# A change to a kernel

A Trainium2 kernel in raw Bass. Each change is traced through the code before it is run; then its result is given, and at the end why.

## The inputs

From the reference program:

~~~python
D_MODEL = 1024
BATCH = 1
SEQ = 1024
DEPTH = 1
HEAD_DIM = 64
ATTN_HEADS = 8
ATTN_W = ATTN_HEADS * HEAD_DIM
CONV_W = 256
MEM_HEADS = 4
MEM_W = MEM_HEADS * HEAD_DIM
MIX_W = ATTN_W + CONV_W + MEM_W
N_MEM = 256
DILATED_PATTERNS = ((128, 1), (512, 4), (2048, 16))
ROPE_THETA = 500000.0
ROT_DIM = HEAD_DIM // 4
CONV_K = 31
FFN_CONV_K = 3
D_FF = 2816
IN_COLS = 3 * ATTN_W + 2 * CONV_W + MEM_W
SPLITS = (ATTN_W, 2 * ATTN_W, 3 * ATTN_W, 3 * ATTN_W + 2 * CONV_W)
NORM_EPS = 1e-6
NEG_INF = -1e30
GRID_W = 64
CTX_LEN = 256
ROPE_THETA_2 = 10000.0
F32 = jnp.float32
A_HEADS = 4
A_QK = HEAD_DIM
A_V = 2 * HEAD_DIM
A_QBLOCK = 128
B_HEADS = 4
B_DK = HEAD_DIM // 2
B_DV = HEAD_DIM
B_GATE_RANK = 16
B_GATE_TAU = 16.0
B_CHUNK = 64
C_HEADS = 4
C_DH = HEAD_DIM
NA_ROWS = 8
NA_COLS = 16
A_WIDTH = A_HEADS * A_V
B_WIDTH = B_HEADS * B_DV
C_WIDTH = C_HEADS * C_DH
MIX_WIDTH = A_WIDTH + B_WIDTH + C_WIDTH
IN_WIDTH = sum(IN_SIZES)
N_GROUPS = 4
EXPERTS_PER_GROUP = 8
TOP_K = 2
def setup_inputs(seed=0):
    out = dict(first_inputs(seed))
    for name, value in second_inputs(seed + 1).items():
        if name != "x":
            out[name + "_2"] = value
    return out
def setup_inputs(seed=0):
    import zlib
    import numpy as np
    out = dict(_drawn_inputs(seed))
    spreads = {}
    factors = {'mix_norm_g': 5.757,
     'mem_norm_g': 8.0,
     'q_norm_g': 8.0,
     'k_norm_g': 8.0,
     'mq_norm_g': 8.0,
     'mk_norm_g': 8.0,
     'conv_dw_b': 4.134,
     'conv_ln_g': 5.199,
     'conv_ln_b': 6.263,
     'ffn_norm_g': 3.53,
     'ffn_dw_b': 3.458,
     'b_mod_2': 2.802,
     'norm1_g_2': 8.0,
     'norm2_g_2': 5.651,
     'diff_lambda_2': 4.728,
     'diff_sub_g_2': 43.133,
     'gla_w_decay_2': 3.892,
     'gla_b_decay_2': 8.0,
     'gla_norm_g_2': 8.0,
     'na_rel_bias_2': 64.0,
     'b_router_group_2': 8.0,
     'b_router_expert_2': 27.761,
     'final_g_2': 8.823}
    for name, (base, spread) in spreads.items():
        noise = np.random.default_rng([zlib.crc32(name.encode()), seed]).standard_normal(out[name].shape)
        drawn = base * np.exp(spread * noise) if base else spread * noise
        out[name] = jnp.asarray(drawn.astype(out[name].dtype))
    for name, factor in factors.items():
        out[name] = (out[name] * factor).astype(out[name].dtype)
    return out
~~~

## The kernel

This version passes the check below. Parts that the changes do not touch are left out, as marked.

~~~python
from contextlib import ExitStack
import numpy as np
import concourse.bass as bass
from concourse import mybir
F32 = mybir.dt.float32
I32 = mybir.dt.int32
U32 = mybir.dt.uint32
U8 = mybir.dt.uint8
ACT = mybir.ActivationFunctionType
ALU = mybir.AluOpType
AX = mybir.AxisListType
P = 128
T = 1024
# ... lines 14 to 16 left out
NCTX = 256
FF = 2816
KF = FF // P
BANK = 512
EPS = 1e-6
NEG = -1e30
SCALE = 64.0 ** -0.5
class Phase:
    def __init__(self, nc, tag):
        self.nc, self.tag, self.ctx, self.sems = nc, tag, ExitStack(), []
# ... lines 27 to 32 left out
    def sb(self, name, shape, dt=F32):
        return self.ctx.enter_context(self.nc.sbuf_tensor(f"{self.tag}_{name}", shape, dt))
    def ps(self, name, shape, dt=F32):
        return self.ctx.enter_context(self.nc.psum_tensor(f"{self.tag}_{name}", shape, dt))
    def sem(self, name):
        self.sems.append(self.nc.alloc_semaphore(f"{self.tag}_{name}"))
        return self.sems[-1]
class Steps:
    def __init__(self, eng, sem):
        self.eng, self.sem, self.n, self.i, self.k = eng, sem, 0, None, 0
# ... lines 43 to 47 left out
    def done(self, ins):
        ins.then_inc(self.sem, 1)
        if self.i is None:
            self.n += 1
            self.eng.wait_ge(self.sem, self.n)
        else:
            self.k += 1
            self.eng.wait_ge(self.sem, self.i * self.per + (self.n + self.k))
def chunks(n, size=BANK):
    return [(a, min(size, n - a)) for a in range(0, n, size)]
# ... lines 58 to 62 left out
    def __init__(self, nc, sb, tag, w_dram, K, count, first=0):
        self.dram, self.K, self.count, self.first = w_dram, K, count, first
        self.R = 4 if K <= KD else 2
# ... lines 66 to 70 left out
    def start(self, sp):
        for u in range(min(self.R, self.count)):
            self.load(sp, 0, u)
class Loads:
    def __init__(self, copies, weights=None):
        self.copies, self.weights = copies, weights
    def start(self, sp):
        if self.weights:
            self.weights.start(sp)
        for dst, src, sem in self.copies:
            sp.dma_start(dst, src).then_inc(sem, 16)
def head_norm(nc, tag, cst, x, gain, blk=64, eps_rows=None, gate=None, ahead=None):
    tiles = x.shape[1]
    per = P // blk
    window = cst[f"window{blk}"]
    at_ = (window.shape[1] - per) // 2
    with Phase(nc, tag) as ph:
        sq = ph.sb("sq", [P, 2, T])
        rows = ph.sb("rows", [P, tiles, TT, per])
# ... lines 90 to 98 left out
        with nc.Block() as block:
            if ahead:
                @block.sync
                def _(sp):
                    ahead.start(sp)
# ... lines 104 to 139 left out
            def _(dve):
# ... lines 141 to 149 left out
                def widen(i):
                    dve.wait_ge(rooted, i + 1)
                    V.reciprocal(flat(rows, i), flat(rows, i)).then_inc(inverted, 1)
# ... lines 153 to 155 left out
                    V.tensor_copy(wide[:, i % 2, :].rearrange("p (t h n) -> p t h n", t=TT, h=per), rows[:, i].unsqueeze(
                        3).broadcast_to([P, TT, per, blk])).then_inc(widened, 1)
# ... lines 158 to 169 left out
                    if i:
                        widen(i - 1)
                    if i >= 2:
                        finish(i - 2)
# ... lines 174 to 191 stand in the diff
        groups = [[(u, x) for u in range(2) for x in range(seen)]]
    else:
        groups = [[(u, x) for x in range(a, min(a + 4, seen))] for u in range(2) for a in range(0, seen, 4)]
    ng = len(groups)
    heads = 1 if diff is not None else 2
    with Phase(nc, tag) as ph:
        if scratch is None:
            prob = ph.sb("prob", [P, NP, 2, NS])
        else:
# ... lines 201 to 207 stand in the diff
        mixing = ph.sb("mixing", [P, I, 2])
        if packed:
            s_ps = ph.ps("s_ps", [P, 5, BANK])[:].rearrange("p a n -> p (a n)").rearrange("p (s u n) -> p s u n", s=1, u=2)
        else:
            s_ps = ph.ps("s_ps", [P, SB, 2, wide])
        x_ps = ph.ps("x_ps", [P, 3 if packed else 4, BANK])
# ... lines 214 to 260 stand in the diff
                            pe.wait_ge(half_done, i + 1)
                        mm = nc.tensor.matmul(s_ps[:, i % SB, u, o:o + w], q[r, m, t * P:(t + 1) * P],
                                              keys[s][0][r, m, a:a + w], start=True, stop=True)
                        if packed and u == 0 and o == T:
                            mm.then_inc(half_done, 1)
                    mm.then_inc(s_ready, 1)
                def turn(i):
                    for g, group in enumerate(groups):
                        j = i * ng + g
                        if g == 0 or (diff is None and group[0][0] != groups[g - 1][0][0]):
                            pe.wait_ge(d_ready, i + 1 if diff is not None else 2 * i + group[-1][0] + 1)
                        if j >= 2:
                            pe.wait_ge(t_free, j - 1)
# ... lines 274 to 276 left out
                        mm.then_inc(t_ready, 1)
                def values(j, part=0, of=1):
                    m = j // 2
                    if part == 0:
# ... lines 281 to 303 stand in the diff
                scores(1)
                for i in range(I):
                    if i + 2 < I:
                        scores(i + 2)
                    if PT == 2 and i >= 4:
                        values(i // 4 - 1, i % 4, 4)
                        turn(i)
                        continue
                    if i % 4 == 0 and i:
                        values(i // 4 - 1)
                    turn(i)
# ... lines 315 to 323 stand in the diff
                    nc.scalar.activation(p, p, ACT.Exp, bias=negm[:, i, u:u + 1], scale=-1.0,
                                         accum_out=den[:, i, u:u + 1]).then_inc(p_ready, 1)
                def keep(i, g):
                    t, j = i % tiles, i * ng + g
# ... lines 328 to 346 stand in the diff
                    for g in range(ng):
                        keep(i, g)
            @block.vector
            def _(dve):
                st = Steps(dve, step)
                V = nc.vector
                def top(i, u):
                    m, t = i // tiles, i % tiles
                    if u == 0:
                        dve.wait_ge(s_ready, i + 1)
                        if i >= NP:
# ... lines 358 to 368 stand in the diff
                    if diff is None:
                        for u in range(2):
                            dve.wait_ge(p_ready, 2 * i + u + 1)
                            st.done(V.reciprocal(mixing[:, i, u:u + 1], den[:, i, u:u + 1]))
                            V.tensor_scalar(prob[:, a, u, :], prob[:, a, u, :], mixing[:, i, u:u + 1], None,
                                            ALU.mult).then_inc(d_ready, 1)
                    else:
                        dve.wait_ge(p_ready, 2 * i + 2)
# ... lines 377 to 379 left out
                        V.scalar_tensor_tensor(out=prob[:, a, 0, :], in0=prob[:, a, 1, :], scalar=mixing[:, i, 1:2],
                                               in1=prob[:, a, 0, :], op0=ALU.mult, op1=ALU.add).then_inc(d_ready, 1)
                def result(j):
                    dve.wait_ge(o_ready, j + 1)
                    V.tensor_copy(out[:, j // 2, j % 2 * BANK:j % 2 * BANK + BANK], o_banks[j % PO]).then_inc(o_free, 1)
# ... lines 385 to 397 left out
def dilated_attention(nc, cst, pairs, q, k, v, vc, vc_in, bias, bias_in):
    out = q
    tiles = T // P
    I = pairs * tiles
    NP, PT = 3, 2
    parts = ([("class", c, x) for x in range(2) for c in range(4)] + [("near", t, t % tiles) for t in range(5)])
    with Phase(nc, "a1") as ph:
        prob = ph.sb("prob", [P, NP, 2, 4 * P])
        probT = ph.sb("probT", [P, PT, 2, 4, 4 * P])
        ends = ph.sb("ends", [P, pairs, P])
        negm, den, mixing = (ph.sb(s, [P, I, 2]) for s in ("negm", "den", "mixing"))
        s_ps = ph.ps("s_ps", [P, 2, 2, BANK])
        t_ps = ph.ps("t_ps", [P, 2, BANK])
        o_ps = ph.ps("o_ps", [P, 2, BANK])
        joined, s_ready, max_ready, p_ready, scaled = (ph.sem(s) for s in (
            "joined", "s_ready", "max_ready", "p_ready", "scaled"))
        t_ready, t_free, o_ready, o_free, step = (ph.sem(s) for s in ("t_ready", "t_free", "o_ready", "o_free", "step"))
# ... lines 415 to 419 left out
        with nc.Block() as block:
# ... lines 421 to 486 left out
                def exps(i, u):
                    act.wait_ge(max_ready, 2 * i + u + 1)
                    p = prob[:, i % NP, u, :]
                    nc.scalar.activation(p, p, ACT.Exp, bias=negm[:, i, u:u + 1], scale=-1.0,
                                         accum_out=den[:, i, u:u + 1]).then_inc(p_ready, 1)
                def keep(i, u):
                    if i % 4 == 0 and i // 4 >= PT and u == 0:
                        act.wait_ge(o_ready, i // 4 - PT + 1)
                    act.wait_ge(t_ready, 2 * i + u + 1)
                    nc.scalar.activation(probT[:, i // 4 % PT, u, i % 4, :], t_ps[:, u, :], ACT.Copy).then_inc(t_free, 1)
# ... lines 497 to 507 left out
            def _(dve):
# ... lines 509 to 523 left out
                def scale(i):
                    for u in range(2):
                        dve.wait_ge(p_ready, 2 * i + u + 1)
                        st.done(V.reciprocal(mixing[:, i, u:u + 1], den[:, i, u:u + 1]))
                        p = prob[:, i % NP, u, :]
                        V.tensor_scalar(p, p, mixing[:, i, u:u + 1], None, ALU.mult).then_inc(scaled, 1)
                def result(j):
                    m, half = j // 2, j % 2
                    dve.wait_ge(o_ready, j + 1)
# ... lines 533 to 540 left out
                    ins.then_inc(o_free, 1)
                dve.wait_ge(bias_in, 16)
# ... lines 543 to 545 left out
                for i in range(I):
                    scale(i)
                    if i + 2 < I:
                        top(i + 2, 0)
                        top(i + 2, 1)
# ... lines 551 to 579 stand in the diff
    tiles = [("p", c) for c in order] + [("km", 0), ("km", 1), ("vm", 0), ("vm", 1)] + [("v", t) for t in range(TT)]
    J = {name: j for j, name in enumerate(tiles)}
    wide_items = ["rstd", "mean", "q0", "mrstd", "var", "q1", "q2", "q3", "k0", "k1", "k2", "k3", "m0", "m1", "km"]
    S_no = {name: j for j, name in enumerate(wide_items)}
# ... lines 584 to 586 left out
    with Phase(nc, tag) as ph:
        R = 3
# ... lines 589 to 601 left out
        heads = ph.sb("heads", [40, 8, 64])
        cos, sin = ph.sb("cos", [P, T]), ph.sb("sin", [P, T])
        acc = ph.ps("acc", [P, 2, T])
        S = ph.ps("S", [P, T])
        M = ph.ps("M", [P, T])
        posi = proj[:, 10, :].bitcast(I32)
        ang, turns, red = proj[:, 11, :], proj[:, 12, :], proj[:, 13, :]
        window, most = cst["window64"], 18
# ... lines 610 to 617 left out
        x_squared, sum_added, scaled, tile_done, dve_kept, act_kept, S_ready, S_free, M_ready, M_free = (ph.sem(s) for s in (
            "x_squared", "sum_added", "scaled", "tile_done", "dve_kept", "act_kept", "S_ready", "S_free", "M_ready", "M_free"))
# ... lines 620 to 622 left out
        squared, summed, rooted, inverted, heads_ready, step = (ph.sem(s) for s in (
            "squared", "summed", "rooted", "inverted", "heads_ready", "step"))
# ... lines 625 to 919 left out
                def keep(j):
                    kind, c = tiles[j]
                    dve.wait_ge(tile_done, j + 1)
                    if kind == "p":
                        V.tensor_tensor(proj[:, c, :], acc[:, j % 2, :], rstd[:], ALU.mult).then_inc(dve_kept, 1)
                    else:
                        V.tensor_tensor(km[:, c, :], acc[:, j % 2, 0:NMEM], mrstd[:], ALU.mult).then_inc(dve_kept, 1)
# ... lines 927 to 1000 left out
                    ins = V.tensor_copy(heads[g:g + 8], cst["ident"][g:g + 8, g:g + 8].unsqueeze(2).broadcast_to([8, 8, 64]))
# ... lines 1002 to 1004 left out
                V.tensor_tensor(diag[:], cst["ident"].unsqueeze(1).broadcast_to([P, TT, P]),
                                tok[:].unsqueeze(2).broadcast_to([P, TT, P]), ALU.mult).then_inc(tok_ready, 1)
# ... lines 1007 to 1037 left out
                V.tensor_tensor(diag[:, 0:2, :], cst["ident"].unsqueeze(1).broadcast_to([P, 2, P]),
                                mtok[:].unsqueeze(2).broadcast_to([P, 2, P]), ALU.mult).then_inc(mtok_ready, 1)
# ... lines 1040 to 1085 left out
        low = V[:, KF * P:KF * P + 4 * T].rearrange("p (k t) -> p k t", k=4)
# ... lines 1087 to 1108 left out
        done, dve_kept, act_kept, scaled, squared, sum_added, tok_ready, tok_inverted, rstd_ready, step = (ph.sem(s) for s in (
            "done", "dve_kept", "act_kept", "scaled", "squared", "sum_added", "tok_ready", "tok_inverted", "rstd_ready", "step"))
# ... lines 1111 to 1118 left out
        def slot(x):
            return ring[:, pos[x] % 4, :]
# ... lines 1121 to 1264 left out
                V_.tensor_tensor(diag, cst["ident"].unsqueeze(1).broadcast_to([P, TT, P]),
                                 tok[:].unsqueeze(2).broadcast_to([P, TT, P]), ALU.mult).then_inc(tok_inverted, 1)
# ... lines 1267 to 1329 left out
    pairs = [(10, 11), (0, 1), (2, 3), (4, 5), (12, 13), (14, 15), (6, 16)]
    M = len(pairs)
    order = [8, 9] + [c for pair in pairs for c in pair] + [LOW]
    rows = [(0, t) for t in range(TR)] + [(1, t) for t in (TT, TT + 1)] + [(1, t) for t in range(TT)]
# ... lines 1334 to 1343 left out
    def place(c):
        return {8: 0, 9: 1, LOW: 0}[c] if c in (8, 9, LOW) else next(
            2 * ((m + 1) % 2) + pair.index(c) for m, pair in enumerate(pairs) if c in pair)
# ... lines 1347 to 1350 left out
        early = ph.sb("early", [P, 4, T])
# ... lines 1352 to 1364 left out
        spare = hidden[:, KF - 1, BANK:T]
# ... lines 1366 to 1374 left out
        d_ready = [down_ready, ph.sem("d_ready1")]
# ... lines 1376 to 1380 left out
        done, dve_kept, act_kept, c_done, multiplied, summed, squared, sum_added, step = (ph.sem(s) for s in (
            "done", "dve_kept", "act_kept", "c_done", "multiplied", "summed", "squared", "sum_added", "step"))
        prod_done, sum_kept, tsum_ready, wsum_ready = (ph.sem(s) for s in ("prod_done", "sum_kept", "tsum_ready", "wsum_ready"))
        tok_ready, tok_root, tok_inverted, spread, scaled, normed = (ph.sem(s) for s in (
            "tok_ready", "tok_root", "tok_inverted", "spread", "scaled", "normed"))
# ... lines 1386 to 1691 left out
                    V_.tensor_tensor(diag[:, 4 * x:4 * x + 4, :], cst["ident"].unsqueeze(1).broadcast_to([P, 4, P]),
                                     t.unsqueeze(2).broadcast_to([P, 4, P]), ALU.mult).then_inc(tok_inverted, 1)
# ... lines 1694 to 1760 left out
                    def of(j):
                        dve.wait_ge(prod_done, pos["s", m, j] + 1)
                        return bank(("s", m, j))
# ... lines 1764 to 1773 left out
                def turn(y):
                    c = turned[y]
                    dve.wait_ge(swapped[y % 2], 16 * 8 * (y // 2 + 1))
                    V_.tensor_tensor(pr[:, c, :], pr[:, c, :], cos, ALU.mult)
                    st.done(V_.tensor_tensor(partner[:, y % 2, :], partner[:, y % 2, :], sin, ALU.mult))
                    st.done(V_.tensor_tensor(pr[:, c, :], pr[:, c, :], partner[:, y % 2, :], ALU.add))
                    dve.sem_inc(swap_free, 1)
# ... lines 1781 to 1785 left out
                V_.tensor_tensor(cdiag, cst["ident"].unsqueeze(1).broadcast_to([P, 2, P]),
                                 ctok[:].unsqueeze(2).broadcast_to([P, 2, P]), ALU.mult).then_inc(tok_inverted, 1)
# ... lines 1788 to 1804 left out
        step, prod_ready, sum_ready, exp_ready, ready = (ph.sem(s) for s in (
            "step", "prod_ready", "sum_ready", "exp_ready", "ready"))
        with nc.Block() as block:
            @block.scalar
            def _(act):
                act.wait_ge(sum_ready, 1)
                nc.scalar.activation(lam[:], sum_ps[:], ACT.Exp).then_inc(exp_ready, 1)
            @block.tensor
            def _(pe):
                pe.wait_ge(prod_ready, 1)
                nc.tensor.matmul(sum_ps[:], cst["ones"], lam[:], start=True, stop=True).then_inc(sum_ready, 1)
# ... lines 1816 to 1821 left out
                nc.vector.tensor_scalar(sub_g, vecs["sub_g"], 0.8, None, ALU.mult)
# ... lines 1823 to 1830 left out
TT = T // P
# ... lines 1832 to 1839 left out
    C = T // P
    N = len(GLA_HALVES)
    chunk = "p (c t) -> p c t"
    q, k, kc = pr[:, 14, :], pr[:, 6, :], pc[:, 6, :]
    low, low_c = pr[:, 7, :], pc[:, 7, :]
# ... lines 1845 to 1849 left out
        pairs = [V[:, x * 2 * T:(x + 1) * 2 * T].rearrange("p (a t) -> p a t", a=2) for x in range(3)]
# ... lines 1851 to 1856 left out
        S = ph.sb("S", [P, 2, C, 4 * 64])
# ... lines 1858 to 1861 left out
        ps = ph.ps("ps", [P, 8, BANK])
# ... lines 1863 to 1869 left out
        place = (0, 1, 2, 3, 0, 2, 3, 0)
# ... lines 1871 to 1874 left out
        z_ready, read, log_ready, step, own = (ph.sem(s) for s in ("z_ready", "read", "log_ready", "step", "own"))
        scaled, args, powers, weighed, keys_ready, turned, kT_ready, decays, qe_ready = (ph.sem(s) for s in (
            "scaled", "args", "powers", "weighed", "keys_ready", "turned", "kT_ready", "decays", "qe_ready"))
# ... lines 1878 to 2375 left out
            def _(pool):
                pool.wait_ge(ids_kept, 1)
                for u in range(NR):
                    pool.wait_ge(row_stored[u], 16 * len(range(u, TT, NR)))
                pool.indirect_dma_start(xb[0:BR, 0, :], None, h2_dram,
                                        bass.IndirectOffsetOnAxis(ap=r["ids"][0:BR, 0:1], axis=0)).then_inc(x_ready[0], 16)
# ... lines 2382 to 2567 left out
                def turn(i, u):
                    pe.wait_ge(x_ready[u], i * 16 + 16)
                    pe.wait_ge(xT_ready, i * 2 + (u + 1))
                    for k in range(KD):
                        mm = nc.tensor.transpose(x_ps[:, k, 0:BR], xb[0:BR, u, k * P:(k + 1) * P], cst["ident"][0:BR, 0:BR])
                    mm.then_inc(turned, 1)
# ... lines 2574 to 2700 left out
def combine(nc, tag, cst, r, y_dram, h, out):
    NF, NX, NS = 3, 3, 4
    with Phase(nc, tag) as ph:
# ... lines 2704 to 2714 left out
        with nc.Block() as block:
            @block.gpsimd
            def _(pool):
                for t in range(TT):
                    if t >= NF:
                        pool.wait_ge(mixed, t - NF + 1)
                    for a in range(2):
                        pool.indirect_dma_start(f[:, t % NF, a, :], None, y_dram,
                                                bass.IndirectOffsetOnAxis(ap=r["slot"][:, a, t:t + 1], axis=0)
                                                ).then_inc(got[t % NF], 16)
# ... lines 2725 to 2775 left out
            def _(act):
                for t in range(TT):
                    act.wait_ge(mixed, t + 1)
                    nc.scalar.activation(sq[:], x[:, t % NX, :], ACT.Square, accum_out=ss[:, t:t + 1]).then_inc(squared, 1)
                    act.wait_ge(squared, t + 1)
                    nc.scalar.activation(rms[:, t:t + 1], ss[:, t:t + 1], ACT.Sqrt, bias=cst["eps"],
                                         scale=1.0 / D).then_inc(rooted, 1)
            @block.sync
            def _(sp):
                for t in range(TT):
                    sp.wait_ge(finished, t + 1)
                    sp.dma_start(out[t * P:(t + 1) * P, :], x[:, t % NX, :]).then_inc(stored[t % NX], 16)
                for u in range(NX):
                    sp.wait_ge(stored[u], 16 * len(range(u, TT, NX)))
def second_block(nc, din, cst, vecs, h, mod, neg_lam, sub_g, pr, pc, v2, vr, o2_first):
    with ExitStack() as ctx:
# ... lines 2792 to 2810 stand in the diff
            return outer.enter_context(nc.sbuf_tensor(name, shape, dt))
        h2_dram = nc.dram_tensor("h2_dram", (T, D), F32).ap()
        slot, gates = keep("slot", [P, 2, TT], I32), keep("gates", [P, 2, TT])
        blk, ids = keep("blk", [P, NB], I32), keep("ids", [P, NBI], I32)
        count, first_expert = keep("count", [P, 2], I32), keep("first_expert", [P, 1], I32)
        g4, top = keep("g4", [P, TT, 4]), keep("top", [P, TT])
# ... lines 2817 to 2820 left out
        u_ready = [nc.alloc_semaphore("u_ready0"), nc.alloc_semaphore("u_ready1")]
        x_ready = [nc.alloc_semaphore("x_ready0"), nc.alloc_semaphore("x_ready1")]
        with nc.sbuf_tensor("wb", [P, KD, 2 * P], F32) as wb:
# ... lines 2824 to 2831 left out
def constants():
# ... lines 2833 to 2843 left out
    near = logs((abs(near_keys - 64 - (4 * r + c)) <= 64).astype(int))
# ... lines 2845 to 2847 left out
    far_wrap = strided(4 * (near_keys - (240 + r) % 256))
    dilated = np.concatenate([near, far, near_wrap, far_wrap], axis=1)
    t = np.arange(T)
    inv2 = (np.float32(10000.0) ** (-np.arange(16, dtype=f) / np.float32(16))).astype(f)
# ... lines 2852 to 2867 stand in the diff
             "before": before, "freq": freq, "eps": np.full((P, 1), EPS, f), "one": np.ones((P, 1), f), "zero": np.zeros((P, 1), f),
             "heads32": np.kron(np.eye(4), np.ones((32, 1))).astype(f),
# ... lines 2870 to 2876 stand in the diff
        def sb(name, shape, dt=F32):
            return ctx.enter_context(nc.sbuf_tensor(name, shape, dt))
        width = sum(a.shape[1] for a in small.values())
# ... lines 2880 to 2890 left out
        y_dram = nc.dram_tensor("y_dram", (NB * BR, T), F32).ap()
        h_dram = nc.dram_tensor("h_dram", (P, KD, T), F32).ap()
        y_filled, x_back, h_back, down_ready = (nc.alloc_semaphore(x) for x in ("y_filled", "x_back", "h_back", "down_ready"))
# ... lines 2894 to 2896 left out
        with ExitStack() as stack:
            def inner(name, shape, dt=F32):
                return stack.enter_context(nc.sbuf_tensor(name, shape, dt))
# ... lines 2900 to 2907 left out
            with nc.sbuf_tensor("dil", [P, 1216], F32) as dil, nc.sbuf_tensor("vc", [P, 4, 2, BANK], F32) as vc, \
# ... lines 2909 to 2911 left out
                    def _(sp):
                        sp.dma_start(dil[:], din["dilated"]).then_inc(dil_in, 16)
                        for s in range(4):
                            for c in range(4):
                                sp.dma_start(vc[32 * s:32 * s + 32, c], v[c:P:4, s:TT:4, :]).then_inc(vc_in, 16)
                        sp.dma_start(y_dram.rearrange("(b p) n -> p b n", p=P),
                                     din["cos2"].unsqueeze(1).to_broadcast([P, NB * BR // P, T])).then_inc(y_filled, 16)
# ... lines 2919 to 2980 left out
def more(x, d, v, tables, col, wtiles, wrows):
# ... lines 2982 to 2994 left out
    for i in range(2):
        dec[16 * i:16 * i + 16, i] = x["gla_w_decay_2"][0, i]
    d["w_dec"] = np.concatenate([dec] * 4, axis=0)
# ... lines 2998 to 3008 stand in the diff
    lam[0:64] = x["diff_lambda_2"][0].T
    d["final_row"] = x["final_g_2"]
    d["c"] = np.concatenate([x["c_2"][0], x["c_ctx_2"]])
# ... lines 3012 to 3017 left out
def kernel(**inputs):
# ... lines 3019 to 3022 left out
    din = {k: nc.dram_tensor(f"in_{k}", a.shape, mybir.dt.from_np(a.dtype), kind="ExternalInput").ap()
# ... lines 3024 to 3029 left out
~~~

## The check

Each version is built for the chip and then run in the instruction-level simulator with its race detector on. The run must end, and the outputs must be finite and agree with the reference within bounds. A version can fail by a data race, a semaphore race, a deadlock, NaN or inf, wrong values, a read of memory that it has not written, or a refusal by the build. The simulator fills memory that was never written with NaN and refuses most reads of bytes that still belong to an earlier tile.

## Change 1, to the kernel above

~~~diff
--- before.py
+++ after.py
@@ -174,18 +174,17 @@
                 widen(tiles - 1)
                 for i in range(max(tiles - 2, 0), tiles):
                     finish(i)
-def attention(nc, tag, cst, pairs, q, keys, v, KT, bias=None, diff=None, window=None, scratch=None, ahead=None, scale_q=False):
+def attention(nc, tag, cst, pairs, q, keys, v, KT, diff=None, scratch=None, ahead=None):
     out = q
     tiles = T // P
     I = pairs * tiles
     nk = sum(n for _, n in keys)
-    seen = KT if window is None else len(window[0])
+    seen = KT
     NS = seen * P
     wide = -(-NS // BANK) * BANK
     SB = 2 if wide == BANK else 1
     NP = 3
     packed = diff is not None
-    slots = seen if window is None else seen + 1
     if diff is not None:
         groups = [[(0, x) for x in range(a, min(a + 4, seen))] for a in range(0, seen, 4)]
     elif seen <= 2:
@@ -201,7 +200,7 @@
             spare = scratch[:].rearrange("p a b -> p (a b)")
             prob = spare[:, 0:NP * 2 * NS].rearrange("p (a u n) -> p a u n", a=NP, u=2)
         PT = 2 if diff is not None else 1
-        probT = ph.sb("probT", [P, PT, heads, slots, BANK])
+        probT = ph.sb("probT", [P, PT, heads, seen, BANK])
         probT = [probT[:, b] for b in range(PT)]
         negm = ph.sb("negm", [P, I, 2])
         den = diff[1] if diff is not None else ph.sb("den", [P, I, 2])
@@ -214,47 +213,25 @@
         t_banks = [x_ps[:, 0, :], x_ps[:, 1, :]]
         o_banks = [x_ps[:, 2, :]] if packed else [x_ps[:, 2, :], x_ps[:, 3, :]]
         PO = len(o_banks)
-        scaled_q, s_ready, max_ready, p_ready, d_ready = (ph.sem(s) for s in (
-            "scaled_q", "s_ready", "max_ready", "p_ready", "d_ready"))
+        s_ready, max_ready, p_ready, d_ready = (ph.sem(s) for s in ("s_ready", "max_ready", "p_ready", "d_ready"))
         t_ready, t_free, o_ready, o_free, step = (ph.sem(s) for s in ("t_ready", "t_free", "o_ready", "o_free", "step"))
-        bias_ready = ph.sem("bias_ready") if window is not None else None
         half_done = ph.sem("half_done") if packed else None
-        def first_tile(j):
-            return min(window[t][0] for t in range(j % 2 * 4, j % 2 * 4 + 4))
-        def slot(t, x):
-            if window is None:
-                return x
-            return window[t][x] - first_tile(t // 4) if x < seen - 2 else x + 1
         with nc.Block() as block:
             if ahead:
                 @block.sync
                 def _(sp):
                     ahead.start(sp)
-            if window is not None:
-                @block.gpsimd
-                def _(pool):
-                    bias[0](pool, bias_ready, max_ready)
             @block.tensor
             def _(pe):
                 def scores(i):
                     m, t = i // tiles, i % tiles
-                    if t == 0 and scale_q:
-                        pe.wait_ge(scaled_q, m + 1)
                     if i >= SB:
                         pe.wait_ge(max_ready, 2 * (i - SB + 1))
                     if packed:
                         runs = [(0, 1, T, 0, NCTX), (1, 0, 256, 256, BANK), (0, 0, 0, 0, BANK), (1, 0, 768, 768, 256),
                                 (0, 0, BANK, BANK, BANK), (1, 1, T, 0, NCTX), (1, 0, 0, 0, 256)]
                     else:
-                        if window is None:
-                            parts = [(0, a, a, w) for a, w in chunks(keys[0][1])]
-                        else:
-                            k0, nw = window[t][0] * P, (seen - 2) * P
-                            parts = [(0, a, k0 + a, w) for a, w in chunks(nw)]
-                        if len(keys) > 1:
-                            at_ = NS - keys[1][1]
-                            parts += [(1, at_, 0, min(keys[1][1], BANK - at_ % BANK))]
-                        runs = [(u, s, o, a, w) for s, o, a, w in parts for u in range(2)]
+                        runs = [(u, 0, a, a, w) for a, w in chunks(keys[0][1]) for u in range(2)]
                     for u, s, o, a, w in runs:
                         r = slice(64 * u, 64 * u + 64)
                         if packed and u and o == 0:
@@ -281,23 +258,14 @@
                         pe.wait_ge(t_free, (4 * j + 4) * ng)
                         if j >= PO:
                             pe.wait_ge(o_free, j - PO + 1)
-                    if window is None:
-                        parts = [(x, x, 0, BANK) for x in range(seen)]
-                    else:
-                        own = range(j % 2 * 4, j % 2 * 4 + 4)
-                        parts = [(seen - 1, KT - 2, 0, BANK), (seen, KT - 1, 0, BANK)]
-                        for kt in range(first_tile(j), first_tile(j) + 6):
-                            mine = [t for t in own if window[t][0] <= kt <= window[t][seen - 3]]
-                            parts.append((kt - first_tile(j), kt, (mine[0] - own[0]) * P, len(mine) * P))
                     o = o_banks[j % PO]
-                    for y, (x, kt, a, w) in enumerate(parts):
-                        if not part * len(parts) <= y * of < (part + 1) * len(parts):
+                    for x in range(seen):
+                        if not part * seen <= x * of < (part + 1) * seen:
                             continue
                         for u in range(heads):
                             M = P // heads
-                            mm = nc.tensor.matmul(o[M * u:M * u + M, a:a + w], v[:, kt, m * P + M * u:m * P + M * u + M],
-                                                  probT[j % PT][:, u, x, a:a + w], start=(y == 0),
-                                                  stop=(y == len(parts) - 1))
+                            mm = nc.tensor.matmul(o[M * u:M * u + M, :], v[:, x, m * P + M * u:m * P + M * u + M],
+                                                  probT[j % PT][:, u, x, :], start=(x == 0), stop=(x == seen - 1))
                     if part == of - 1:
                         mm.then_inc(o_ready, 1)
                 scores(0)
@@ -315,9 +283,6 @@
                 values(I // 4 - 1)
             @block.scalar
             def _(act):
-                def prepare(m):
-                    if scale_q:
-                        nc.scalar.activation(q[:, m, :], q[:, m, :], ACT.Copy, scale=-SCALE).then_inc(scaled_q, 1)
                 def exps(i, u):
                     act.wait_ge(max_ready, 2 * i + u + 1)
                     p = prob[:, i % NP, u, :]
@@ -328,19 +293,16 @@
                     if i % 4 == 0 and i // 4 >= PT and g == 0:
                         act.wait_ge(o_ready, i // 4 - PT + 1)
                     act.wait_ge(t_ready, j + 1)
-                    to = [(u, slot(t, x)) for u, x in groups[g]]
+                    to = groups[g]
                     cuts = [y for y in range(len(to) + 1) if y in (0, len(to)) or to[y][1] != to[y - 1][1] + 1]
                     for a, b in zip(cuts, cuts[1:]):
                         ins = nc.scalar.activation(
                             probT[i // 4 % PT][:, to[a][0], to[a][1]:to[a][1] + b - a, t % 4 * P:(t % 4 + 1) * P],
                             t_banks[j % 2][:, a * P:b * P].rearrange("p (x n) -> p x n", n=P), ACT.Copy)
                     ins.then_inc(t_free, 1)
-                prepare(0)
                 for u in range(2):
                     exps(0, u)
                 for i in range(I):
-                    if i % tiles == 3 and i // tiles + 1 < pairs:
-                        prepare(i // tiles + 1)
                     if i + 1 < I:
                         exps(i + 1, 0)
                         exps(i + 1, 1)
@@ -358,11 +320,7 @@
                             dve.wait_ge(t_ready, (i - NP + 1) * ng)
                     s = s_ps[:, i % SB, u, 0:NS]
                     p, low = prob[:, i % NP, u, :], negm[:, i, u:u + 1]
-                    if bias is not None:
-                        b = bias[1](dve, bias_ready, m, u, t)
-                        ins = V.tensor_tensor_reduce(p, s, b, 1.0, 3.0e38, ALU.add, ALU.min, low)
-                    else:
-                        ins = V.tensor_scalar(p, s, 1.0 if diff is None else -SCALE, 3.0e38, ALU.mult, ALU.min, accum_out=low)
+                    ins = V.tensor_scalar(p, s, 1.0 if diff is None else -SCALE, 3.0e38, ALU.mult, ALU.min, accum_out=low)
                     ins.then_inc(max_ready, 1)
                 def mix(i):
                     a = i % NP
@@ -551,29 +509,171 @@
                     if i % 4 == 3 and i >= 4:
                         result(i // 4 - 1)
                 result(I // 4 - 1)
-def near_biases(near, tab, made, near_in):
-    classes = [(0, 8, 0), (1, 6, 0), (2, 4, 1), (6, 2, 2), (7, 0, 2)]
-    first = [c[0] for c in classes]
-    def of(t):
-        return max(x for x in range(5) if first[x] <= t)
-    def combine(pool, bias_ready, max_ready):
-        nc = pool.bass
-        pool.wait_ge(near_in, 32)
-        nc.gpsimd.memset(made[:, :, :, 640:896], 0.0)
-        for m in range(2):
-            for c, (t, d0, mask) in enumerate(classes):
-                n = m * 5 + c
-                if n >= 2:
-                    until = (n - 2) // 5 * 8 + (first + [8])[(n - 2) % 5 + 1]
-                    pool.wait_ge(max_ready, 2 * until)
+def near_attention(nc, din, cst, q, k, kx, v, vn, bias, bias_in, vn_in, scratch, ahead):
+    out = q
+    pairs, tiles = 2, T // P
+    I = pairs * tiles
+    NP, PT, NK = 3, 2, 5 * P
+    first_key = (0, 8, 24, 32)
+    parts = [("ctx", 3, 0)] + [("near", c, x) for c in range(4) for x in range(3)] + [("ctx", 4, 1)]
+    with Phase(nc, "an") as ph:
+        prob = scratch[:, 0:NP * 2 * NK].rearrange("p (a u n) -> p a u n", a=NP, u=2)
+        qn = scratch[:, NP * 2 * NK:NP * 2 * NK + pairs * T].rearrange("p (m r c n) -> p m r c n", m=pairs, r=2, c=4)
+        probT = ph.sb("probT", [P, PT, 2, 4, NK])
+        negm, den, mixing = (ph.sb(x, [P, I, 2]) for x in ("negm", "den", "mixing"))
+        s_ps = ph.ps("s_ps", [P, 2, 2 * BANK])
+        t_ps = ph.ps("t_ps", [P, 2, BANK])
+        o_ps = ph.ps("o_ps", [P, 2, BANK])
+        cleared, placed_q, s_ready, max_ready, negated, p_ready, scaled = (ph.sem(x) for x in (
+            "cleared", "placed_q", "s_ready", "max_ready", "negated", "p_ready", "scaled"))
+        t_ready, t_free, o_ready, o_free, step = (ph.sem(x) for x in ("t_ready", "t_free", "o_ready", "o_free", "step"))
+        groups = [[(0, x) for x in range(4)], [(1, x) for x in range(4)], [(0, 4), (1, 4)]]
+        with nc.Block() as block:
+            @block.sync
+            def _(sp):
+                ahead.start(sp)
+                for i in range(3, I):
+                    sp.wait_ge(max_ready, 2 * (i - 2))
+                    sp.dma_start(bias[:, i % 3, :, 0:3 * P], din["near"][i].rearrange("p (u n) -> p u n", u=2)).then_inc(
+                        bias_in[i % 3], 16)
+            @block.gpsimd
+            def _(pool):
+                for b in range(3):
+                    nc.gpsimd.memset(bias[:, b, :, 3 * P:5 * P], 0.0).then_inc(cleared, 1)
+            @block.tensor
+            def _(pe):
+                def scores(i):
+                    m, t = i // tiles, i % tiles
+                    R, C = t // 4, t % 4
+                    if C == 0:
+                        pe.wait_ge(placed_q, i // 4 + 1)
+                    for a, b in ((0, 3 * P), (3 * P, 4 * P), (4 * P, 5 * P)):
+                        for u in range(2):
+                            r = slice(64 * u, 64 * u + 64)
+                            if a == 0 and i:
+                                pe.wait_ge(max_ready, 2 * (i - 1) + u + 1)
+                            if a == 0:
+                                keys = k[r, m, :].rearrange("p (r c) -> p r c", c=64)[
+                                    :, 4 * R:4 * R + 12, first_key[C]:first_key[C] + 32]
+                            else:
+                                keys = kx[r, m, a - 3 * P:b - 3 * P]
+                            mm = nc.tensor.matmul(s_ps[:, u, a:b], qn[r, m, R, C, :], keys, start=True, stop=True)
+                            if b == 5 * P:
+                                mm.then_inc(s_ready, 1)
+                def turn(i):
+                    for g, group in enumerate(groups):
+                        j = 3 * i + g
+                        if g < 2:
+                            pe.wait_ge(scaled, 2 * i + g + 1)
+                        if j >= 2:
+                            pe.wait_ge(t_free, j - 1)
+                        for y, (u, x) in enumerate(group):
+                            mm = nc.tensor.transpose(t_ps[:, j % 2, y * P:(y + 1) * P], prob[:, i % NP, u, x * P:(x + 1) * P],
+                                                     cst["ident"])
+                        mm.then_inc(t_ready, 1)
+                def values(j, part=0, of=1):
+                    m, R = j // 2, j % 2
+                    if part == 0:
+                        pe.wait_ge(t_free, 12 * j + 12)
+                        if j == 0:
+                            pe.wait_ge(vn_in, 16 * 16)
+                        if j >= 2:
+                            pe.wait_ge(o_free, j - 1)
+                    for y, (kind, a, b) in enumerate(parts):
+                        if not part * len(parts) <= y * of < (part + 1) * len(parts):
+                            continue
+                        for u in range(2):
+                            o, f = o_ps[64 * u:64 * u + 64, j % 2, :], slice(m * P + 64 * u, m * P + 64 * u + 64)
+                            if kind == "ctx":
+                                lhsT, rhs = v[:, TT + b, f], probT[:, j % PT, u, :, a * P:(a + 1) * P]
+                            else:
+                                lhsT = vn[:, 4 * (a // 2) + R + b, 256 * (a % 2) + f.start:256 * (a % 2) + f.stop]
+                                rhs = probT[:, j % PT, u, a, b * P:(b + 1) * P]
+                                o = o[:, a * P:(a + 1) * P]
+                            mm = nc.tensor.matmul(o, lhsT, rhs, start=(y == 0), stop=(y == len(parts) - 1))
+                    if part == of - 1:
+                        mm.then_inc(o_ready, 1)
+                scores(0)
+                scores(1)
+                for i in range(I):
+                    if i + 2 < I:
+                        scores(i + 2)
+                    if i >= 4:
+                        values(i // 4 - 1, i % 4, 4)
+                    turn(i)
+                values(I // 4 - 1)
+            @block.scalar
+            def _(act):
+                def place(m, R):
+                    nc.scalar.activation(qn[:, m, R].rearrange("p c (a b) -> p c a b", b=16),
+                                         q[:, m, R * BANK:(R + 1) * BANK].rearrange("p (a c b) -> p c a b", c=4, b=16),
+                                         ACT.Copy, scale=SCALE).then_inc(placed_q, 1)
+                def exps(i, u):
+                    act.wait_ge(negated, i + 1)
+                    p = prob[:, i % NP, u, :]
+                    nc.scalar.activation(p, p, ACT.Exp, bias=negm[:, i, u:u + 1],
+                                         accum_out=den[:, i, u:u + 1]).then_inc(p_ready, 1)
+                def keep(i, g):
+                    if i % 4 == 0 and i // 4 >= PT and g == 0:
+                        act.wait_ge(o_ready, i // 4 - PT + 1)
+                    act.wait_ge(t_ready, 3 * i + g + 1)
+                    b = i // 4 % PT
+                    if g < 2:
+                        ins = nc.scalar.activation(probT[:, b, g, i % 4, 0:4 * P], t_ps[:, (3 * i + g) % 2, :], ACT.Copy)
+                    else:
+                        ins = nc.scalar.activation(probT[:, b, :, i % 4, 4 * P:5 * P],
+                                                   t_ps[:, (3 * i + g) % 2, 0:2 * P].rearrange("p (u n) -> p u n", u=2), ACT.Copy)
+                    ins.then_inc(t_free, 1)
+                for m in range(pairs):
+                    for R in range(2):
+                        place(m, R)
                 for u in range(2):
-                    nc.gpsimd.tensor_tensor(made[:, n % 2, u, 0:640], near[:, mask, :],
-                                            tab[:, m * 2 + u, d0 * 64:d0 * 64 + 640], ALU.subtract).then_inc(bias_ready, 1)
-    def use(dve, bias_ready, m, u, t):
-        n = m * 5 + of(t)
-        dve.wait_ge(bias_ready, 2 * n + u + 1)
-        return made[:, n % 2, u, :]
-    return combine, use
+                    exps(0, u)
+                for i in range(I):
+                    if i + 1 < I:
+                        exps(i + 1, 0)
+                        exps(i + 1, 1)
+                    for g in range(3):
+                        keep(i, g)
+            @block.vector
+            def _(dve):
+                st = Steps(dve, step)
+                V = nc.vector
+                def top(i, u):
+                    dve.wait_ge(s_ready, 2 * i + u + 1)
+                    if u == 0:
+                        dve.wait_ge(bias_in[i % 3], 16 * (i // 3 + 1))
+                        if i < 3:
+                            dve.wait_ge(cleared, i + 1)
+                        if i >= NP:
+                            dve.wait_ge(t_ready, 3 * (i - NP + 1))
+                    V.tensor_tensor_reduce(prob[:, i % NP, u, :], s_ps[:, u, 0:NK], bias[:, i % 3, u, :], 1.0, -3.0e38,
+                                           ALU.add, ALU.max, negm[:, i, u:u + 1]).then_inc(max_ready, 1)
+                    if u == 1:
+                        dve.wait_ge(max_ready, 2 * i + 2)
+                        V.tensor_scalar(negm[:, i, :], negm[:, i, :], -1.0, None, ALU.mult).then_inc(negated, 1)
+                def scale(i):
+                    for u in range(2):
+                        dve.wait_ge(p_ready, 2 * i + u + 1)
+                        st.done(V.reciprocal(mixing[:, i, u:u + 1], den[:, i, u:u + 1]))
+                        p = prob[:, i % NP, u, :]
+                        V.tensor_scalar(p, p, mixing[:, i, u:u + 1], None, ALU.mult).then_inc(scaled, 1)
+                def result(j):
+                    m, R = j // 2, j % 2
+                    dve.wait_ge(o_ready, j + 1)
+                    V.tensor_copy(out[:, m, R * BANK:(R + 1) * BANK].rearrange("p (a c b) -> p c a b", c=4, b=16),
+                                  o_ps[:, j % 2, :].rearrange("p (c a b) -> p c a b", c=4, b=16)).then_inc(o_free, 1)
+                for i in range(2):
+                    for u in range(2):
+                        top(i, u)
+                for i in range(I):
+                    scale(i)
+                    if i + 2 < I:
+                        top(i + 2, 0)
+                        top(i + 2, 1)
+                    if i % 4 == 3 and i >= 4:
+                        result(i // 4 - 1)
+                result(I // 4 - 1)
 def front(nc, din, cst, pack, vec, vecs, n, proj, conv, km, v, vm, spare):
     tag = "f1"
     order = [0, 2, 1, 3] + list(range(4, 14))
@@ -2792,19 +2892,21 @@
             def sb(name, shape, dt=F32):
                 return ctx.enter_context(nc.sbuf_tensor(name, shape, dt))
             diff_den = sb("diff_den", [P, 4 * TT, 2])
-            with nc.semaphore("near_in") as near_in:
-                attention(nc, "ad", cst, 4, pr[:, 8:12, :], [(pr[:, 0:4, :], T), (pc[:, 0:4, :], NCTX)], v2[:, :, 0:512],
-                          TT + 2, diff=(neg_lam[:], diff_den), scratch=h)
-                tab = sb("tab", [P, 4, 18 * 64])
-                spare = h[:].rearrange("p a b -> p (a b)")
-                near = spare[:, 3 * 2 * 896:3 * 2 * 896 + 3 * 640].rearrange("p (a n) -> p a n", a=3)
-                made = pr[:, 0:4, :].rearrange("p a b -> p (a b)")[:, 0:4 * 896].rearrange("p (a u n) -> p a u n", a=2, u=2)
-                tables = Loads([(near, din["near"], near_in), (tab[:], din["rpb"], near_in)])
-                head_norm(nc, "hs", cst, pr[:, 8:12, :], sub_g, blk=P, eps_rows=diff_den[:, :, 0], ahead=tables)
-                window = [[min(max(2 * t - 4, 0), 6) // 2 + x for x in range(5)] + [TT, TT + 1] for t in range(TT)]
-                attention(nc, "an", cst, 2, pr[:, 12:14, :], [(pr[:, 4:6, :], T), (pc[:, 4:6, :], NCTX)],
-                          v2[:, :, 512:768], TT + 2, bias=near_biases(near, tab, made, near_in), window=window, scratch=h,
-                          scale_q=True, ahead=o2_first)
+            attention(nc, "ad", cst, 4, pr[:, 8:12, :], [(pr[:, 0:4, :], T), (pc[:, 0:4, :], NCTX)], v2[:, :, 0:512],
+                      TT + 2, diff=(neg_lam[:], diff_den), scratch=h)
+            bias_in = [ctx.enter_context(nc.semaphore(f"near_in{b}")) for b in range(3)]
+            vn_in = ctx.enter_context(nc.semaphore("vn_in"))
+            bias = pr[:, 0:4, :].rearrange("p a b -> p (a b)")[:, 0:3 * 10 * P].rearrange("p (a u n) -> p a u n", a=3, u=2)
+            vn = v2[:, 0:TT, 0:512]
+            early = [(bias[:, i, :, 0:3 * P], din["near"][i].rearrange("p (u n) -> p u n", u=2), bias_in[i]) for i in range(3)]
+            for c, col in enumerate((0, 8, 24, 32)):
+                for s in range(4):
+                    a = 64 * (s % 2) + col
+                    early.append((vn[32 * s:32 * s + 32, c // 2 * 4:c // 2 * 4 + 4, c % 2 * 256:c % 2 * 256 + 256],
+                                  v2[a:a + 32, s // 2:TT:2, 512:768], vn_in))
+            head_norm(nc, "hs", cst, pr[:, 8:12, :], sub_g, blk=P, eps_rows=diff_den[:, :, 0], ahead=Loads(early))
+            near_attention(nc, din, cst, pr[:, 12:14, :], pr[:, 4:6, :], pc[:, 4:6, :], v2[:, :, 512:768], vn, bias, bias_in, vn_in,
+                           h[:].rearrange("p a b -> p (a b)"), o2_first)
 def experts_block(nc, din, cst, vecs, h, h_dram, mod, a2, big, pc, vr, V, w_o2, dec_in, y_dram, y_filled, out, stack):
     with ExitStack() as outer:
         def keep(name, shape, dt=F32):
@@ -2852,16 +2954,6 @@
     ang_r, ang_c = (t // 64).astype(f)[:, None] * inv2, (t % 64).astype(f)[:, None] * inv2
     cos2 = np.tile(np.concatenate([np.cos(ang_r)] * 2 + [np.cos(ang_c)] * 2, axis=1).T, (2, 1)).astype(f)
     sin2 = np.tile(np.concatenate([-np.sin(ang_r), np.sin(ang_r), -np.sin(ang_c), np.sin(ang_c)], axis=1).T, (2, 1)).astype(f)
-    p = np.arange(P)
-    near = np.zeros((P, 8, 10, 64), f)
-    for q in range(8):
-        r, base = 2 * q + p // 64, min(max(2 * q - 4, 0), 6)
-        r0 = np.clip(r - 4, 0, 8)
-        c0 = np.clip(p % 64 - 8, 0, 48)
-        kr, kc = base + np.arange(10), np.arange(64)
-        rows = (kr[None] >= r0[:, None]) & (kr[None] < r0[:, None] + 8)
-        colm = (kc[None] >= c0[:, None]) & (kc[None] < c0[:, None] + 16)
-        near[:, q] = np.where(rows[:, :, None] & colm[:, None, :], 0, -NEG)
     window64, window128 = np.zeros((P, 38), f), np.zeros((P, 7), f)
     window64[0:64, 18] = window64[64:, 19] = window128[:, 3] = 1
     small = {"ones": np.ones((P, P), f), "ident": ident, "window64": window64, "window128": window128,
@@ -2870,7 +2962,7 @@
              "index": np.tile(np.arange(E_, dtype=f) - 1024, (P, 1)),
              "block": np.tile(np.arange(NB, dtype=f), (P, 1)), "lane": np.tile(np.arange(P, dtype=f), (P, 1)),
              "token": (np.arange(P)[:, None] + P * np.arange(TT)[None, :]).astype(f)}
-    return small, {"dilated": dilated, "cos2": cos2, "sin2": sin2, "near": near.reshape(P, 8 * 640)}
+    return small, {"dilated": dilated, "cos2": cos2, "sin2": sin2}
 def program(nc, din, out, upto=99):
     small, tables = constants()
     with ExitStack() as ctx:
@@ -2998,11 +3090,18 @@
     i, j = np.arange(P)[:, None], np.arange(P)[None, :]
     d["gla_masks"] = np.stack([((i // (2 * m_) == j // (2 * m_)) & (i // m_ != j // m_)).astype(np.uint8) for m_ in GLA_HALVES],
                               axis=1)
-    d["cos2"], d["sin2"], d["near"] = tables["cos2"], tables["sin2"], tables["near"].reshape(P, TT, 640)[:, [0, 2, 6]]
-    p = np.arange(P)
-    dr = np.clip(np.arange(18)[None, :] - p[:, None] // 64 - 1, 0, 14)
-    dc = np.clip(np.arange(64)[None, :] - p[:, None] % 64 + 15, 0, 30)
-    d["rpb"] = x["na_rel_bias_2"][0][:, dr[:, :, None], dc[:, None, :]].transpose(1, 0, 2, 3).reshape(P, 4, 18 * 64)
+    d["cos2"], d["sin2"] = tables["cos2"], tables["sin2"]
+    p, y = np.arange(P)[:, None], np.arange(3 * P)[None, :]
+    near = np.full((4, TT, P, 3 * P), NEG, w.dtype)
+    for t in range(TT):
+        row, c = 8 * (t // 4) + p // 16, 16 * (t % 4) + p % 16
+        key_row, key_col = 4 * (t // 4) + y // 32, (0, 8, 24, 32)[t % 4] + y % 32
+        row0, col0 = np.clip(row - 4, 0, 8), np.clip(c - 8, 0, 48)
+        seen = (key_row >= row0) & (key_row < row0 + 8) & (key_col >= col0) & (key_col < col0 + 16)
+        dr, dc = np.where(seen, key_row - row + 7, 0), np.where(seen, key_col - c + 15, 0)
+        for i in range(4):
+            near[i, t][seen] = x["na_rel_bias_2"][0, i][dr, dc][seen]
+    d["near"] = near.reshape(2, 2, TT, P, 3 * P).transpose(0, 2, 3, 1, 4).reshape(2 * TT, P, 6 * P)
     d["w_route"] = wrows(np.concatenate([x["w_router_group_2"][0], x["w_router_expert_2"][0]], axis=1))
     d["w_eup"], d["w_edown"] = x["w_expert_up_2"][0], x["w_expert_down_2"][0]
     lam = np.zeros((P, 4), w.dtype)
~~~

### Trace

1. The hunks, in order.
- `attention` loses `bias`, `window`, `scale_q`, `slots`, `scaled_q`, `bias_ready`, `prepare` and the pool block; `probT` is sized by `seen`.
- `near_biases` gives way to `near_attention`: `prob` and `qn` in `h`, new `probT`, PSUM `s_ps` [P,2,1024], `t_ps`, `o_ps`, twelve semaphores.
- `second_block`: `bias` in `pr[:, 0:4]`, `vn` in `v2[:, 0:8, 0:512]`, `bias_in[0..2]`, `vn_in`, 19 early DMAs.
- `constants` drops `near`; `more` builds `d["near"]` as [16, 128, 768].

2. Trimmed `attention`. Every removed branch needed `window`, `bias` or `scale_q`, and the removed waits (`scaled_q`, `bias_ready`) sat inside them. With `window is None`, `slot(t, x)` returned `x` and `parts` was `(x, x, 0, BANK)`, so the new loops issue identical matmuls. The "ad" call is packed and never reaches the edited `else`. Any other caller is left out.

3. Space. PSUM: 4 + 2 + 2 = 8 banks. `prob` is 3·2·640 = 3840 floats and `qn` 2048, ending at float 5888 of `h`; the packed call already carves 3·2·1280 = 7680 from it. `probT` is 2·2·4·640·4 = 40960 bytes, against 1·2·8·512·4 = 32768 plus `tab` at 18432 before, so SBUF use falls. `bias` is 3840 of 4096 floats.

4. Score banks. `s_ps[:, u]` spans banks 2u, 2u+1. Columns 0:384 and 384:512 lie in the first, 512:640 in the second; no output crosses a bank. The two row tiles (partitions 0 and 64) write different banks. Each matmul is a single `start=True` group, so clearing bits loses nothing. Does `scores(i)` overwrite what `top(i-1, u)` reads? The wait `max_ready >= 2*(i-1)+u+1` comes before the first write of each u: values 1, 2 at i=1 and 29, 30 at i=15, the counts after `top(i-1, u)`. `s_ready` rises after the last write per u, and the Trainium skill's "TensorE: Matmul & The Clock Gate" states that matmuls complete in program order.

5. Operands. `keys` is [64, 12, 32] with steps 64 and 1 inside one partition row, 384 columns; R=1 takes rows 4..15, C=3 columns 32..63, in bounds. `qn[r, m, R, C, :]` is [64,128]. `place` writes `qn[c, a, b]` from token R·512 + 64a + 16c + b, so query p is row 8R + p//16, column 16C + p%16, as in `more`. All four `place` calls are first on ACT; `placed_q >= i//4+1` covers (m, R). `result(j)` overwrites `q` after `o_ready`, downstream of every `place` through `p_ready`.

6. Bias ring. Slot i%3 is reloaded after `max_ready >= 2*(i-2)`: at i=3 that is 2, both `top(0, u)` done; at i=15 it is 26, `top(12, 1)` done. `bias_in[i%3] >= 16*(i//3+1)` counts one DMA per tile, each semaphore with one DMA in flight: tile 15 waits for 96 on slot 0 (tiles 0, 3, …, 15). The memsets cover columns 384:640, disjoint from the DMAs, and `cleared >= i+1` guards the first read of each slot. `near[i]` has i = 8m + t and layout (u, n) after the transpose; head is 2m+u.

7. Mask coverage. Row 7 (R=0) needs key rows 3..10 within 0..11; row 8 (R=1) needs 4..11 within 4..15. C=1: `col0` runs 8..23, ending at 38 within 8..39; C=2: 24..39, ending at 54 within 24..55; C=3: 40..48, ending at 63. `dr` lies in 0..14 and `dc` in 0..30. Scores carry +SCALE, bias is added, the maximum is negated, and Exp uses scale 1. Masked −1e30 gives 0, and each row holds finite entries.

8. `negm`. `dve.wait_ge(max_ready, 2*i+2)` orders the in-place negation after both accumulator outputs; `exps` waits for `negated >= i+1`. `scale` waits on `p_ready` and `st.done` guards the pointer scalar. `top(i)` reuses `prob` slot i%3 after `t_ready >= 3*(i-2)`, all three groups of `turn(i-3)`.

9. Transposes. j = 3i+g uses bank j%2 after `t_free >= j-1`, which is `keep` of j−2. Group 2 follows group 1's wait on `scaled`. `keep` fills chunks 0..3 per u and chunk 4 for both, so `probT[:, b, u, i%4, 0:640]` is fully written. Buffer b is refilled at i=8 after `o_ready >= 1`, at i=12 after 2.

10. The `vn` DMAs. Partition 32s+w, index (c//2)·4+n receives `v2` partition 64(s%2)+col+w of tile s//2+2n, which is grid row s+4n, column col+w. Chunk x of tile R holds key rows 4R+4x+s, so n = R+b, at most 3, matching `4*(a//2)+R+b`. Source columns 512:768 and destination 0:512 are disjoint; destinations are disjoint among themselves. Partition steps occur in dim 0 only. `vn_in >= 256` is the full count of 16 DMAs. The old readers of those bytes ended with the "ad" block, and context tiles 8, 9 stay untouched.

11. PSUM flags in `values`. y=0 is the context matmul over all 512 columns with `start=True`; u=0 and u=1 write quadrants 0–1 and 2–3. The Trainium skill's "PSUM — Partial Sum Buffer" states the first-matmul clear covers the bank times the written quadrants, so u=1 leaves u=0's bits set. The 12 near parts and y=13 accumulate. The split of 14 parts in four gives y 0–3, 4–6, 7–10, 11–13. Interleaved scores and transposes use other banks. The rhs [128, 4, 128] column order is (C, query), which `result` undoes with the rearrange of `place`. `o_free >= j-1` protects bank j%2.

12. Deadlock? At i=0 PE's `scores(2)` needs `max_ready` 3, 4 from the DVE prologue; `turn(0)` needs `scale(0)`, fed by ACT's prologue. `top(3)` needs `turn(0)` and `scores(3)`, both issued before `turn(1)`, and ACT's `keep(0)` follows `exps(1)`, which needs only `top(1)`. At i=4, `values(0, 0)` needs `t_free >= 12`, after `exps(4)`, which needs `top(4)` from DVE trip 2. At i=7 DVE's `result(0)` needs part 3, behind `scores(9)`, needing `top(8)` from trip 6. `keep(8, 0)` finds `o_ready` at 1. The final `values(3)` needs `t_free` 48 and `result(1)`, issued at trip 11. No cycle forms. Each semaphore has a single incrementing engine or a full DMA count.

13. Weighing. No printed line yields a fault. The body of `head_norm` and the contents of `o2_first` are left out, as is any clash of them with `h`, `pr[:, 0:4]` or `v2`. The riskiest new access is the in-flight reload of `bias` beside `top`'s reads, closed by `sp.wait_ge(max_ready, 2 * (i - 2))`; next is the `vn` read, closed by `pe.wait_ge(vn_in, 16 * 16)`. The version should pass.

Verdict before the run: it passes the check (chance of passing: 80 in 100).

### Result

The version passed the check. It also gave the right result on a Trainium2 chip.

## Why change 1 passed

A near version failed with a data race:

~~~text
PsumBankConflict: PSUM bank conflict (core 0): DVE READ(an_s_ps) and the earlier PE WRITE(an_s_ps) both use PSUM bank 1, partitions 0-31, and nothing orders them: the earlier instruction is PE instruction #3792 and engine DVE is only synchronized with PE instructions through #3791.
Prior Instruction I-9847 :  PE Matmult out=[dt.float32@an_s_ps_set+640:[[2560, 128], [1, 384]]] in=[dt.float32@big_set+4104:[[22528, 64], [64, 12], [1, 32]], dt.float32@h_set+3968:[[8192, 64], [1, 128]]] start_tensor_calc=True stop_tensor_calc=True tile_size=(64, 128) tile_position=(0, 0) 
[cut]
~~~

From that version to this one (the hunks that bear on the fault; 2 others are left out):

~~~diff
--- before.py
+++ after.py
@@ -522,7 +522,7 @@
         probT = ph.sb("probT", [P, PT, 2, 4, NK])
         negm, den, mixing = (ph.sb(x, [P, I, 2]) for x in ("negm", "den", "mixing"))
-        s_ps = ph.ps("s_ps", [P, 5 * BANK])[:].rearrange("p (u b n) -> p u b n", u=2, b=2)
+        s_ps = ph.ps("s_ps", [P, 2, 2 * BANK])
         t_ps = ph.ps("t_ps", [P, 2, BANK])
-        o_ps = ph.ps("o_ps", [P, BANK])
+        o_ps = ph.ps("o_ps", [P, 2, BANK])
         cleared, placed_q, s_ready, max_ready, negated, p_ready, scaled = (ph.sem(x) for x in (
             "cleared", "placed_q", "s_ready", "max_ready", "negated", "p_ready", "scaled"))
@@ -548,24 +548,17 @@
                     if C == 0:
                         pe.wait_ge(placed_q, i // 4 + 1)
-                    if i >= 2:
-                        pe.wait_ge(max_ready, 2 * (i - 1))
-                    def runs(u):
-                        base = NK * (2 * u + i % 2)
-                        cuts = [0] + [x for x in range(P, NK, P) if x == 3 * P or (base + x) % BANK == 0] + [NK]
-                        return list(zip(cuts, cuts[1:]))
-                    both = [(u, a, b) for u in range(2) for a, b in runs(u)]
-                    both.sort(key=lambda x: (x[1], x[0]))
-                    for u, a, b in both:
-                        r = slice(64 * u, 64 * u + 64)
-                        if i and (NK * (2 * u + i % 2) + a) // BANK == 2:
-                            pe.wait_ge(s_ready, 2 * i)
-                        if a < 3 * P:
-                            keys = k[r, m, :].rearrange("p (r c) -> p r c", c=64)[
-                                :, 4 * R + a // 32:4 * R + b // 32, first_key[C]:first_key[C] + 32]
-                        else:
-                            keys = kx[r, m, a - 3 * P:b - 3 * P]
-                        mm = nc.tensor.matmul(s_ps[:, u, i % 2, a:b], qn[r, m, R, C, :], keys, start=True, stop=True)
-                        if a == max(x[1] for x in both if x[0] == u):
-                            mm.then_inc(s_ready, 1)
+                    for a, b in ((0, 3 * P), (3 * P, 4 * P), (4 * P, 5 * P)):
+                        for u in range(2):
+                            r = slice(64 * u, 64 * u + 64)
+                            if a == 0 and i:
+                                pe.wait_ge(max_ready, 2 * (i - 1) + u + 1)
+                            if a == 0:
+                                keys = k[r, m, :].rearrange("p (r c) -> p r c", c=64)[
+                                    :, 4 * R:4 * R + 12, first_key[C]:first_key[C] + 32]
+                            else:
+                                keys = kx[r, m, a - 3 * P:b - 3 * P]
+                            mm = nc.tensor.matmul(s_ps[:, u, a:b], qn[r, m, R, C, :], keys, start=True, stop=True)
+                            if b == 5 * P:
+                                mm.then_inc(s_ready, 1)
                 def turn(i):
                     for g, group in enumerate(groups):
@@ -648,12 +641,12 @@
                 V = nc.vector
                 def top(i, u):
+                    dve.wait_ge(s_ready, 2 * i + u + 1)
                     if u == 0:
                         dve.wait_ge(bias_in[i % 3], 16 * (i // 3 + 1))
-                        dve.wait_ge(s_ready, 2 * i + 2)
                         if i < 3:
                             dve.wait_ge(cleared, i + 1)
                         if i >= NP:
                             dve.wait_ge(t_ready, 3 * (i - NP + 1))
-                    V.tensor_tensor_reduce(prob[:, i % NP, u, :], s_ps[:, u, i % 2, :], bias[:, i % 3, u, :], 1.0, -3.0e38,
+                    V.tensor_tensor_reduce(prob[:, i % NP, u, :], s_ps[:, u, 0:NK], bias[:, i % 3, u, :], 1.0, -3.0e38,
                                            ALU.add, ALU.max, negm[:, i, u:u + 1]).then_inc(max_ready, 1)
                     if u == 1:
~~~

The tightest place is `s_ps`, where PE writes the next scores while DVE reads the last. The deciding rule is in the Trainium skill's "PSUM — Partial Sum Buffer" and in the message: two engines collide on one bank and quadrant even at disjoint columns.

The near version packed four 640-column buffers into `[P, 5 * BANK]`. `top(0, 0)` read columns 0..639, banks 0 and 1. `scores(1)` began at `an_s_ps_set+640` with 384 columns, 640..1023, in bank 1. The operand `h_set+3968` is 3840 + 128, `qn` at C=1, so I-9847 is the first matmul of `scores(1)`. Its `max_ready` wait stood under `if i >= 2`, so trip 1 had none. The guard is not the fault: the value `2 * (i - 1)` is 0 at i=1 and on later trips covers only the reads of tile i−2, while the u=0 buffers of tiles i−1 and i share bank 1. The reading instruction is cut from the message, but the code fixes it as `top(0, 0)`: its wait for `s_ready` 2 covers only `scores(0)`, matching "through #3791", while `top(0, 1)` reads columns 1280..1919 in banks 2 and 3 and `top(1, 0)` waits for `s_ready` 4.

Here `ph.ps("s_ps", [P, 2, 2 * BANK])` gives each u two whole banks: 0–1 and 2–3. `pe.wait_ge(max_ready, 2 * (i - 1) + u + 1)` holds the first write of each u until `top(i-1, u)` has finished, from i=1 on, and `dve.wait_ge(s_ready, 2 * i + u + 1)` holds the read until that u's last write. The near version on a chip: not run.

The trace in hindsight. The forecast was right. Step 4 decided it: banks 2u and 2u+1 per u, and the `max_ready` wait at 1, 2 for i=1 and 29, 30 for i=15. Step 13 ranked the `bias` reload riskiest; the near version failed at the score banks instead.

Step 2 is false in "Every removed branch needed `window`, `bias` or `scale_q`": the removed `if len(keys) > 1` branch needed only an unpacked call with a second set of keys.

Steps 2 and 13 rested on left-out lines: other callers of `attention`, the body of `head_norm`, and `o2_first`. The pass and the right result on the chip show that none of them broke this run.

To carry over. When a change packs or double-buffers PSUM buffers whose width is not a multiple of 512 floats, turn each buffer's column range into bank numbers and check that a wait orders every PE write against every other engine's read of a shared bank. Run trips 0 and 1 by hand, and check which tile's reads the wait value covers: a double-buffer wait for tile i−2 does not order the write against the read of tile i−1 in a shared bank.
